# A change to a kernel

A Trainium2 kernel in Tile. Each change is traced through the code before it is run; then its result is given, and at the end why.

## The inputs

From the reference program:

~~~python
D_MODEL = 1024
BATCH = 1
SEQ = 256
DEPTH = 2
N_A_LAYERS = DEPTH // 2
N_B_LAYERS = DEPTH - N_A_LAYERS
HGRN_EXPAND = 128
HGRN_HEADS = D_MODEL // HGRN_EXPAND
HGRN_DK = HGRN_EXPAND
HGRN_DV = D_MODEL // HGRN_HEADS
HGRN_D_KEY = HGRN_HEADS * HGRN_DK
HGRN_D_VAL = HGRN_HEADS * HGRN_DV
HGRN_CHUNK = 64
NSA_HEADS = 16
NSA_KV_HEADS = 4
NSA_GROUP = NSA_HEADS // NSA_KV_HEADS
NSA_HEAD_DIM = D_MODEL // NSA_HEADS
NSA_Q_WIDTH = NSA_HEADS * NSA_HEAD_DIM
N_BRANCH = 3
CMP_BLOCK = 32
CMP_STRIDE = 16
CMP_HIDDEN = 256
SEL_BLOCK = 64
N_SELECT = 16
WINDOW = 512
Q_BLOCK = 128
ROPE_THETA = 10000.0
FFN_HIDDEN = -(-8 * D_MODEL // (3 * 256)) * 256
EPS = 1e-6
NEG_INF = -1e30
FORCE_SCORE = 1e9
kernel_name = 'yoco_hgrn2_nsa_hybrid'
_drawn_inputs = setup_inputs
def setup_inputs(seed: int = 0) -> dict:
    key = jax.random.key(seed)
    ks = jax.random.split(key, 24)
    D = D_MODEL
    def nrm(k, shape, scale):
        return jax.random.normal(k, shape, jnp.float32) * scale
    def gain(k, shape):
        return 1.0 + nrm(k, shape, 0.02)
    return {
        'x': nrm(ks[0], (BATCH, SEQ, D), 1.0),
        'c': nrm(ks[1], (BATCH, D), 1.0),
        'ada_w': nrm(ks[2], (2 * DEPTH, D, 3 * D), 0.5 * D ** -0.5),
        'ada_b': nrm(ks[3], (2 * DEPTH, 3 * D), 0.02),
        'norm_mix': gain(ks[4], (DEPTH, D)),
        'norm_ffn': gain(ks[5], (DEPTH, D)),
        'hgrn_w_in': nrm(ks[6], (N_A_LAYERS, D, 2 * HGRN_D_KEY + 2 * HGRN_D_VAL), D ** -0.5),
        'hgrn_lower_bounds': nrm(ks[7], (N_A_LAYERS, HGRN_D_KEY), 0.5),
        'hgrn_out_norm': gain(ks[8], (N_A_LAYERS, HGRN_DV)),
        'hgrn_w_out': nrm(ks[9], (N_A_LAYERS, HGRN_D_VAL, D), HGRN_D_VAL ** -0.5),
        'kv_ada_w': nrm(ks[10], (D, 2 * D), 0.5 * D ** -0.5),
        'kv_ada_b': nrm(ks[11], (2 * D,), 0.02),
        'kv_norm': gain(ks[12], (D,)),
        'nsa_w_kv': nrm(ks[13], (D, 2 * N_BRANCH * NSA_KV_HEADS * NSA_HEAD_DIM), D ** -0.5),
        'nsa_k_norm': gain(ks[14], (N_BRANCH, NSA_HEAD_DIM)),
        'cmp_pos': nrm(ks[15], (2, CMP_BLOCK, NSA_HEAD_DIM), 0.1),
        'cmp_w1': nrm(ks[16], (2, CMP_BLOCK * NSA_HEAD_DIM, CMP_HIDDEN), (CMP_BLOCK * NSA_HEAD_DIM) ** -0.5),
        'cmp_w2': nrm(ks[17], (2, CMP_HIDDEN, NSA_HEAD_DIM), CMP_HIDDEN ** -0.5),
        'nsa_w_q': nrm(ks[18], (N_B_LAYERS, D, NSA_Q_WIDTH + N_BRANCH * NSA_HEADS), D ** -0.5),
        'nsa_q_norm': gain(ks[19], (N_B_LAYERS, NSA_HEAD_DIM)),
        'nsa_w_out': nrm(ks[20], (N_B_LAYERS, NSA_Q_WIDTH, D), NSA_Q_WIDTH ** -0.5),
        'ffn_w_in': nrm(ks[21], (DEPTH, D, 2 * FFN_HIDDEN), D ** -0.5),
        'ffn_w_out': nrm(ks[22], (DEPTH, FFN_HIDDEN, D), FFN_HIDDEN ** -0.5),
    }
def setup_inputs(seed=0):
    import zlib
    import numpy as np
    out = dict(_drawn_inputs(seed))
    spreads = {}
    factors = {'norm_mix': 8.0,
     'norm_ffn': 6.905,
     'hgrn_out_norm': 8.0,
     'kv_ada_b': 8.0,
     'kv_norm': 24.347,
     'nsa_k_norm': 23.483,
     'cmp_pos': 26.454,
     'nsa_q_norm': 23.612}
    for name, (base, spread) in spreads.items():
        noise = np.random.default_rng([zlib.crc32(name.encode()), seed]).standard_normal(out[name].shape)
        drawn = base * np.exp(spread * noise) if base else spread * noise
        out[name] = __import__('jax').numpy.asarray(drawn.astype(out[name].dtype))
    for name, factor in factors.items():
        out[name] = (out[name] * factor).astype(out[name].dtype)
    return out
~~~

## The kernel

This version passes the check below. Parts that the changes do not touch are left out, as marked.

~~~python
from contextlib import ExitStack
import numpy as np
import concourse.bacc as bacc
import concourse.bass as bass
import concourse.tile as tile
from concourse import mybir
from concourse.bass_utils import run_bass_kernel_spmd
F32 = mybir.dt.float32
F32R = mybir.dt.float32r
BF16 = mybir.dt.bfloat16
U32 = mybir.dt.uint32
I32 = mybir.dt.int32
AF = mybir.ActivationFunctionType
ALU = mybir.AluOpType
AX = mybir.AxisListType
PSUM = bass.MemoryType.PSUM
P = 128
S = 256
D = 1024
KD = 8
FH = 2816
NF = FH // P
CH = 2048
RAW = 4
DEFER = 3
XBUFS = 14
XMOD, XOFF = 5, 9
PTS = 3
QACT, KACT = 0x0F, 0xF0
CSTK = 7
PRI = {"gates": -100, "av": 10, "res": 60, "rot": -15, "fh": 60}
EPS = 1e-6
NEG = -1e30
LEVELS = (1, 2, 4, 8, 16, 32, 64, 128)
LOW = (1, 2, 4, 8, 16)
ON_PE = ("s1", "g0", "g2", "s3")
def _ada_ss(l):
    return [("pe_ss" if f"s{l}" in ON_PE else "ada_ss", l, i) for i in range(8)]
def _ada_g(l):
    return [("pe_g" if f"g{l}" in ON_PE else "ada_g", l, i) for i in range(4)]
ORDER = {
# ... lines 42 to 52 left out
def _insert(main, extra, at):
    out, j = [], 0
    for i, c in enumerate(main + [None]):
        while j < len(at) and at[j] <= i:
            out.append(extra[j])
            j += 1
        if c is not None:
            out.append(c)
    assert j == len(extra)
    return out
# ... lines 63 to 90 left out
SCHED = schedule()
COLS = {}
# ... lines 93 to 98 left out
NCOLS = _o
CST = {}
_o = 0
for _n, _w in (("ident", 128), ("bd64", 128), ("cos", 256), ("sin", 256), ("caus", 256),
               ("cmpb", 32), ("cmpm", 32), ("m_d", 32), ("m_l", 80), ("bm4", 4), ("bm8", 8), ("sel", 32)):
    CST[_n] = (_o, _o + _w)
    _o += _w
NCST = _o
def constants():
    c = np.zeros((P, NCST), np.float32)
    def put(n, a):
        c[:, CST[n][0]:CST[n][1]] = a.reshape(P, -1)
    put("ident", np.eye(P, dtype=np.float32))
    p = np.arange(P)
    put("bd64", (p[:, None] // 64 == p[None, :] // 64).astype(np.float32) / 64)
    ex = np.arange(0, 64, 2, dtype=np.float32) / np.float32(64)
    inv = np.float32(1) / np.power(np.float64(10000), ex.astype(np.float64)).astype(np.float32)
    ang = (np.arange(S, dtype=np.float32)[:, None] * inv[None, :]).astype(np.float64)
    put("cos", np.cos(ang).astype(np.float32).T[p % 32])
    put("sin", np.sin(ang).astype(np.float32).T[p % 32] * np.where(p % 64 < 32, -1, 1)[:, None].astype(np.float32))
    caus = np.zeros((P, 2, P), np.float32)
    caus[:, 1] = np.where(p[None, :] <= p[:, None], 0.0, NEG)
    put("caus", caus)
    t = p[:, None] + 128 * np.arange(2)[None, :]
    cc = np.arange(16)
    vis = (cc * 16 + 31 <= t[:, :, None]) & (cc < 15)
    put("cmpb", np.where(vis, 0.0, NEG).astype(np.float32))
    put("cmpm", vis.astype(np.float32))
    loc = p % 32
    put("m_d", (loc[:, None] == np.arange(32)[None, :]).astype(np.float32))
    ml = np.zeros((P, 5, 16), np.float32)
    for i, b in enumerate(LOW):
        j = np.arange(16)
        blk = j // b
        ml[:, i] = (loc[:, None] // (2 * b) == blk[None, :]) & (loc[:, None] % (2 * b) < b)
    put("m_l", ml)
    put("bm4", (p[:, None] // 32 == np.arange(4)[None, :]).astype(np.float32))
    put("bm8", (p[:, None] // 16 == np.arange(8)[None, :]).astype(np.float32))
    sel = np.zeros((P, 32), np.float32)
    sel[p, p // 64] = 1.0 / 64
    put("sel", sel)
    return c
def row_constants():
    r = np.zeros((P, 4, P), np.float32)
    for m in range(4):
        for h in range(2):
            r[32 * m + h, m, 64 * h:64 * h + 64] = 1.0
    return r.reshape(P, 4 * P)
def first(name):
    def wrap(f):
        def g(self, *a, **k):
            n = PRI.get(name, 0)
            if not n:
                return f(self, *a, **k)
            with self.tc.high_priority(offset=n):
                return f(self, *a, **k)
        return g
    return wrap
class K:
    def __init__(self, ctx, tc, a, stop=None):
        self.ctx, self.tc, self.nc, self.a, self.stop = ctx, tc, tc.nc, a, stop
    def pool(self, name, bufs=1, space=None):
        kw = dict(name=name, bufs=bufs)
        if space is not None:
            kw["space"] = space
        return self.ctx.enter_context(self.tc.tile_pool(**kw))
    def build(self):
# ... lines 166 to 172 left out
        crow = self.tp.tile([P, D], F32, tag="junk", bufs=1, name="crow")
        nc.scalar.dma_start(crow[0:1], self.a["crow"])
        self.x = self.cp.tile([P, KD, S], F32, name="x")
        for h in range(2):
            nc.sync.dma_start(self.x[:, 4 * h:4 * h + 4], self.a["x"][:, 4 * h:4 * h + 4])
        self.cols = self.cp.tile([P, NCOLS], F32, name="cols")
        nc.scalar.dma_start(self.cols, self.a["cols"])
        self.cst = self.cp.tile([P, NCST], F32, name="cst")
        nc.scalar.dma_start(self.cst[:, :P], self.a["cst"][:, :P])
        self.oneD = self.cp.tile([P, 1], F32, name="oneD")
        nc.vector.memset(self.oneD, 1.0 / D)
        self.ones = self.cp.tile([P, P], F32, name="ones")
        nc.vector.memset(self.ones, 1.0)
        self.zero = self.cp.tile([P, P], BF16, name="zero")
        nc.vector.memset(self.zero, 0.0)
        self.eps = self.cp.tile([P, 1], F32, name="eps")
# ... lines 189 to 199 left out
        self.crep = self.cp.tile([P, D], F32, name="crep")
# ... lines 201 to 205 left out
        self.b1 = self.cp.tile([P, 112], F32, name="b1")
        nc.vector.tensor_scalar_add(self.b1, self.cols[:, lo:lo + 112], 1.0)
        cc = self.cp.tile([P, 8], F32, name="cc")
        self.act(cc, self.col("c"), AF.Silu)
        self.c32 = self.cp.tile([P, 8, 32], F32, name="c32")
# ... lines 211 to 221 left out
    def dump(self):
        self.nc.sync.dma_start(self.a["out"], self.x)
    def col(self, n, i=None):
        lo, hi = COLS[n]
        if i is not None:
            return self.cols[:, lo + i:lo + i + 1]
        return self.cols[:, lo:hi]
    def c(self, n):
        lo, hi = CST[n]
        return self.cst[:, lo:hi]
    def issue(self, n):
        n = min(n, len(SCHED), min(self.held, default=n) + RAW)
        while self.n_dma < n:
            t = self.rawp.tile([P, CH], F32, tag="raw", name=f"raw{self.n_dma}")
            c = CH // 2 if SCHED[self.n_dma][0] == "half" else CH
            self.nc.sync.dma_start(t[:, :c], self.a["w"][self.n_dma, :, :c])
            self.raw[self.n_dma] = t
            self.n_dma += 1
    def process(self):
# ... lines 241 to 246 left out
        if kind in ("lin", "half"):
            ws = []
            for h in range(1 if kind == "half" else 2):
# ... lines 250 to 253 left out
                wh = pool.tile([P, c], F32R, tag="wh", name=f"wh{n}_{h}")
                wl = pool.tile([P, c], F32R, tag="wl", name=f"wl{n}_{h}")
# ... lines 256 to 267 left out
    def fetch(self, name, i, ahead=1):
        while len(self.ready) < 1 + ahead and self.n_proc < len(SCHED):
            if SCHED[self.n_proc][0] == "raw" and self.ready:
                break
            self.process()
        r = self.ready.pop(0)
        assert r[:2] == (name, i), (r[:2], name, i)
        return r[2]
    def fetch_raw(self, name, i):
        while (name, i) not in self.rawready:
            self.process()
        return self.rawready.pop((name, i))
    def release_raw(self, n):
        self.held.remove(n)
        self.issue(self.n_proc + RAW)
    def ada_tiles(self, l):
        if l not in self.mraw:
            self.mraw[l] = self.cp.tile([P, 24], F32, name=f"mod{l}")
            self.mods[("A*", l)] = self.cp.tile([P, 8], F32, name=f"modA{l}")
        return self.mraw[l], self.mods[("A*", l)], self.col("kv_ada_b" if l == "kv" else f"ada_b{l}")
    def gain(self, l):
        return {0: "norm_mix0", 1: "norm_ffn0", 2: "norm_mix1", 3: "norm_ffn1", "kv": "kv_norm"}[l]
    def bias1(self, l):
        n = 24 * l if l != "kv" else 96
        return self.b1[:, n:n + 16]
    def ada(self, kind, l, i, t):
        nc = self.nc
        m, A, bias = self.ada_tiles(l)
        c0, c1 = (i, 8 + i) if kind == "ada_ss" else (16 + 2 * i, 17 + 2 * i)
        for h, c in enumerate((c0, c1)):
            junk = self.tp.tile([P, D], F32, tag="junk", bufs=1, name="junk")
# ... lines 299 to 312 left out
    def ada_pe(self, kind, l, i, t):
# ... lines 314 to 316 left out
        if i == 0:
            self.aps = self.pp.tile([P, 512], F32, tag="ada", bufs=1, name=f"adaps{kind}{l}")
# ... lines 319 to 327 left out
        m, A, bias = self.ada_tiles(l)
        nb = q // P
        sm = self.tp.tile([P, 512], F32, tag="junk", bufs=1, name="adasm")
        nc.scalar.copy(sm[:, :q], self.aps[:, :q])
        pt = self.m_tile([P, 4, P], "adat")
# ... lines 333 to 344 left out
    def adas(self, n):
        while n and SCHED[self.n_proc][0].startswith(("pe", "ada")):
            self.process()
            n -= 1
    def need(self, key):
        while key not in self.mods:
            self.process()
        return self.mods[key]
    def act(self, out, in_, func, **kw):
        nc = self.nc
        want = 18 if func == AF.Silu else 6
        if want != self.aset:
            load = nc.scalar.add_instruction(mybir.InstLoadActFuncSet(
                act_func_set_id=want, name=nc.get_next_instruction_name(), engine=nc.scalar.engine, ins=[], outs=[]))
            for i in self.aphase:
                self.after(load, i)
            self.aset, self.aload, self.aphase = want, load, []
        r = nc.scalar.activation(out, in_, func, **kw)
        self.after(r, self.aload)
        self.aphase.append(r)
    def after(self, later, earlier):
        self.tc.add_manual_dep(later.ins, earlier.ins.name, mybir.DependencyInfo(
            mybir.DependencyClass.NoSync, mybir.DependencyReason.DATA), reason="activation tables")
    def rsqrt_cols(self, v, n, tag):
        nc = self.nc
        y = self.tp.tile([P, n], F32, tag=tag + "y", name=tag + "y")
        t = self.tp.tile([P, n], F32, tag=tag + "t", name=tag + "t")
        nc.vector.tensor_scalar(y.bitcast(I32), v.bitcast(I32), 1, None, op0=ALU.logical_shift_right)
        nc.vector.tensor_scalar(y.bitcast(I32), y.bitcast(I32), -1, 0x5F3759DF, op0=ALU.mult, op1=ALU.add)
        for _ in range(3):
            nc.vector.tensor_tensor(t, y, y, op=ALU.mult)
            nc.vector.scalar_tensor_tensor(t, t, -0.5, v, op0=ALU.mult, op1=ALU.mult)
            nc.vector.scalar_tensor_tensor(y, t, 1.5, y, op0=ALU.add, op1=ALU.mult)
        return y
    def rsqrt(self, v, shape, tag):
        nc = self.nc
        n = shape[0]
        y = self.tp.tile(shape, F32, tag=tag + "y", bufs=1, name=tag + "y")
        self.act(y, v, AF.Ln, bias=self.eps[:n])
        self.act(y, y, AF.Exp, scale=-0.5)
        t = self.tp.tile(shape, F32, tag=tag + "t", bufs=1, name=tag + "t")
# ... lines 386 to 388 left out
        r = self.tp.tile(shape, F32, tag=tag + "r", bufs=1, name=tag + "r")
        nc.vector.tensor_tensor(r, t, y, op=ALU.mult)
        return r
    def sigmoid(self, out, v, shape):
        nc = self.nc
        t = self.s2.tile(shape, F32, tag="sg", bufs=1, name="sg")
        nc.vector.tensor_scalar_min(t, v, 0.0)
        self.act(t, t, AF.Exp)
        nc.scalar.activation(out, v, AF.Abs)
        self.act(out, out, AF.Exp, scale=-1.0)
        nc.vector.tensor_scalar_add(out, out, 1.0)
        nc.vector.reciprocal(out, out)
        nc.vector.tensor_tensor(out, out, t, op=ALU.mult)
    def split(self, hi, lo, v):
        self.nc.scalar.copy(hi, v)
        self.nc.vector.tensor_tensor(lo, v, hi.bitcast(F32), op=ALU.subtract)
    def mm3(self, ps, wh, wl, hh, hl, first, last):
        mm = self.nc.tensor.matmul
        mm(ps, lhsT=wh, rhs=hh, start=first, stop=False)
        mm(ps, lhsT=wh, rhs=hl, start=False, stop=False)
        mm(ps, lhsT=wl, rhs=hh, start=False, stop=last)
    def acc_tile(self, name):
        return self.pp.tile([P, 2, 256], F32, tag="acc", bufs=3, name=name)
    def m_tile(self, shape, name):
        return self.pp.tile(shape, F32, tag="m", bufs=4, name=name)
    def gemm(self, ps, w, hh, hl, n=256):
        for k in range(len(w)):
            self.mm3(ps, w[k][0], w[k][1], hh[:, k, :n], hl[:, k, :n], k == 0, k == len(w) - 1)
    def tiles(self, w):
        return [(w[0][:, e * P:(e + 1) * P], w[1][:, e * P:(e + 1) * P]) for e in range(8)]
    def h_tiles(self, which):
        hh = self.hp.tile([P, KD, 258], F32R, tag=f"hh{which}", name=f"hh{which}")
        hl = self.hp.tile([P, KD, 258], F32R, tag=f"hl{which}", name=f"hl{which}")
        return hh, hl
    def set_shift(self, hh, hl, l):
        nc = self.nc
        sh = self.need(("shift", l)).rearrange("p (k o) -> p k o", o=1)
        z = self.zero[:, :8].rearrange("p (k o) -> p k o", o=1)
        nc.vector.tensor_copy(hh[:, :, 256:257], sh)
        nc.vector.tensor_tensor(hl[:, :, 256:257], sh, hh[:, :, 256:257].bitcast(F32), op=ALU.subtract)
        nc.vector.tensor_copy(hh[:, :, 257:258], z)
        nc.vector.tensor_copy(hl[:, :, 257:258], z)
    def scale_chunk(self, hh, hl, x, m, A):
        nc = self.nc
        nc.scalar.activation(hh[:, m, :256], x[:, m], AF.Identity, scale=A[:, m:m + 1])
        nc.vector.scalar_tensor_tensor(hl[:, m, :256], x[:, m], A[:, m:m + 1], hh[:, m, :256].bitcast(F32),
                                       op0=ALU.mult, op1=ALU.subtract)
    def stat(self, x, m):
        nc = self.nc
        sq = self.tp.tile([P, S], F32, tag="sq", name="sq")
        nc.scalar.activation(sq, x[:, m], AF.Square)
        if m == 0:
            self.ssum = sq
        else:
            nsum = self.tp.tile([P, S], F32, tag="ssum", name="ssum")
            nc.vector.tensor_tensor(nsum, self.ssum, sq, op=ALU.add)
            self.ssum = nsum
    def first_stat(self):
        nc = self.nc
        sq = self.hp.tile([P, KD * 258], F32, tag="hh1", name="sqs")[:, :KD * S].rearrange("p (k s) -> p k s", k=KD)
        mean = self.tp.tile([P, 2, P], F32, tag="dg", bufs=1, name="mean")[:, 0]
# ... lines 450 to 461 left out
        y = self.tp.tile([P, S], F32, tag="sq", name="fy")
        t = self.tp.tile([P, S], F32, tag="sq", name="ft")
# ... lines 464 to 468 left out
        self.rstd = self.cp.tile([P, S], F32, tag="rstd", bufs=2, name="rstd")
        nc.vector.tensor_tensor(self.rstd, t, y, op=ALU.mult)
    def stat_end(self, ps=None):
# ... lines 472 to 477 left out
        v = self.tp.tile([P, 2], F32, tag="nv", name="nv")
        nc.vector.tensor_scalar_add(v, ps, EPS)
        r = self.rsqrt_cols(v, 2, "n")
        dg = self.tp.tile([P, 2, P], F32, tag="dg", bufs=1, name="dg")
# ... lines 482 to 485 left out
        self.rstd = self.cp.tile([P, S], F32, tag="rstd", bufs=2, name="rstd")
        nc.scalar.copy(self.rstd.rearrange("p (a b) -> p a b", a=2), pb)
    def full_chunk(self, hh, hl, m, A, sh, pool):
        nc = self.nc
        t = pool.tile([P, S], F32, tag="t0", name="t0")
        nc.vector.scalar_tensor_tensor(t, self.x[:, m], A[:, m:m + 1], self.rstd, op0=ALU.mult, op1=ALU.mult)
        self.last_hh = nc.scalar.activation(hh[:, m, :256], t, AF.Identity, bias=sh[:, m:m + 1])
        nc.vector.scalar_tensor_tensor(hl[:, m, :256], t, sh[:, m:m + 1], hh[:, m, :256].bitcast(F32),
                                       op0=ALU.add, op1=ALU.subtract)
    def full_pair(self, which, l, xr, pool, on_act):
        nc = self.nc
        hh, hl = self.h_tiles(which)
        A, sh = self.need(("A", l)), self.need(("shift", l))
        for m in range(KD):
            t = pool.tile([P, S], F32, tag="t0", name="t0")
            if on_act >> m & 1:
                nc.scalar.activation(t, xr[:, m], AF.Identity, scale=A[:, m:m + 1], bias=sh[:, m:m + 1])
            else:
                nc.vector.tensor_scalar(t, xr[:, m], A[:, m:m + 1], sh[:, m:m + 1], op0=ALU.mult, op1=ALU.add)
            self.split(hh[:, m, :256], hl[:, m, :256], t)
        return hh, hl
    @first("fh")
    def full_h(self, which, l, pool):
        hh, hl = self.h_tiles(which)
        A, sh = self.need(("A", l)), self.need(("shift", l))
        for m in range(KD):
            self.full_chunk(hh, hl, m, A, sh, pool)
        return hh, hl
    n_def = -1
    def gemm_deferred(self, ws, h, pool, name, ub=2):
        nc = self.nc
        u = pool.tile([P, 2, S], F32, tag="u", bufs=ub, name="u")
        sw = pool.tile([P, 2], F32, tag="sw", bufs=4, name="sw")
        for m in range(2):
            self.n_def = (self.n_def + 1) % 6
            if self.n_def < 3:
                ps = self.pp.tile([P, 512], F32, tag="acc", bufs=3, name=f"{name}_{m}")
            elif self.n_def == 3:
                ps = self.pp.tile([P, 512], F32, tag="ada", bufs=1, name=f"{name}_{m}")
# ... lines 525 to 531 left out
    def residual(self, ps, m, gate, nxt):
        nc = self.nc
        xn = self.x
        nc.vector.scalar_tensor_tensor(xn[:, m], ps, gate[:, m:m + 1], xn[:, m], op0=ALU.mult, op1=ALU.add)
        if nxt is None:
            nc.sync.dma_start(self.a["out"][:, m], xn[:, m])
            return
        hh, hl, A = nxt
        self.scale_chunk(hh, hl, xn, m, A)
        self.stat(xn, m)
    def end_residual(self, nxt):
        if nxt is not None:
            self.stat_end()
    def next_h(self, which, l):
        hh, hl = self.h_tiles(which)
        self.set_shift(hh, hl, l)
        return hh, hl, self.need(("A", l))
    def hgrn(self):
# ... lines 550 to 552 left out
        with self.tc.tile_pool(name="hg", bufs=1) as gp, self.tc.tile_pool(name="hg2", bufs=2) as g2:
# ... lines 554 to 556 left out
            pf.append(self.pp.tile([P, 2, 256], F32, tag="ada", bufs=1, name="f3"))
# ... lines 558 to 568 left out
            q = gp.tile([P, 8, S], F32, name="q")
            v = [gp.tile([P, 2, 512], F32, tag=f"v{i}", name=f"v{i}") for i in range(2)]
            s0 = self.hp.tile([P, KD * 258], F32, tag="hh1", name="s0")
            s1 = self.hp.tile([P, KD * 258], F32, tag="hl1", name="s1")
# ... lines 573 to 582 left out
            def values_in(n):
                ps = self.acc_tile(f"hg_i{n}")
                self.gemm_tok(ps, (hh, hl), self.fetch("hg_i", n))
                nc.scalar.copy(v[n // 2][:, :, 256 * (n % 2):256 * (n % 2) + 256], ps)
            def gate_in(n):
                ws = self.fetch("hg_g", n)
                ps = self.acc_tile(f"hg_g{n}")
                for m in range(2):
                    self.gemm(ps[:, m], self.tiles(ws[m]), hh, hl)
                return ps
            def gate_act(n, g):
                gg = g2.tile([P, 2, S], F32, tag="g", name=f"g{n}")
                self.act(gg, g, AF.Silu)
                return gg
            def gate_out(n, gg, oh, ol):
                nc.vector.tensor_tensor(gg, q[:, 2 * n:2 * n + 2], gg, op=ALU.mult)
                self.split(oh[:, 2 * n:2 * n + 2, :256], ol[:, 2 * n:2 * n + 2, :256], gg)
# ... lines 600 to 626 left out
    def gemm_tok(self, ps, h, ws):
        nc = self.nc
        for tt in range(2):
            ts = slice(tt * P, tt * P + P)
            for k in range(KD):
                wh, wl = (t[:, 256 * (k % 4):256 * (k % 4) + 256] for t in ws[k // 4])
                nc.tensor.matmul(ps[:, tt], lhsT=h[0][:, k, ts], rhs=wh, start=k == 0, stop=False)
                nc.tensor.matmul(ps[:, tt], lhsT=h[0][:, k, ts], rhs=wl, start=False, stop=False)
                nc.tensor.matmul(ps[:, tt], lhsT=h[1][:, k, ts], rhs=wh, start=False, stop=k == KD - 1)
    def hgrn_decays(self, fs, qs, g2):
        nc = self.nc
        rfs, Xs = {}, {}
        for i, f in fs.items():
            L = g2.tile([P, 2, S], F32, tag="L", bufs=1, name=f"L{i}")
# ... lines 641 to 643 left out
            rf = g2.tile([P, 2, 2, S], F32, tag="rf", name=f"rf{i}")
# ... lines 645 to 648 left out
        def blk(t, b, half):
            return t.rearrange("p h s -> p (h s)").rearrange("p (n two b) -> p n two b", two=2, b=b)[:, :, half, :]
        def new(i, l):
            if l in (6, 7):
                Xs[i][l] = self.xslots[2 * (i % 2) + l - 6]
            else:
                Xs[i][l] = g2.tile([P, 2, S], F32, tag="X", bufs=XBUFS, name=f"X{i}_{l}")
            return Xs[i][l]
        for i, rf in rfs.items():
            self.act(new(i, 8), rf[:, 0], AF.Exp)
        for l, b in enumerate(LEVELS):
            n = S // b
            for i, rf in rfs.items():
                R, F = rf[:, 0], rf[:, 1]
                X = new(i, l)
# ... lines 664 to 667 left out
                    def end(half):
                        return blk(F, b, half)[:, :, b - 1:b].to_broadcast([P, n, b])
# ... lines 670 to 673 left out
    def hgrn_scores(self, X, q, g2, i):
        nc = self.nc
        psl = self.m_tile([P, 4, 112], f"psl{i}")
        psu = self.m_tile([P, 4, P], f"psu{i}")
        psx = self.m_tile([P, 2, P], f"psx{i}")
        for h in range(2):
            for tt in range(2):
                ht = h * 2 + tt
                base = tt * P
                for j in range(4):
                    s = slice(base + 32 * j, base + 32 * j + 32)
                    nc.tensor.matmul(psl[32 * j:32 * j + 32, ht, 0:32], lhsT=X[8][:, h, s], rhs=q[:, h, s],
                                     start=True, stop=True, tile_position=(0, 32 * j))
                for l, b in enumerate(LOW):
                    for j in range(4):
                        s = slice(base + 32 * j, base + 32 * j + 32)
                        r = X[l][:, h, s].rearrange("p (n two b) -> p n two b", two=2, b=b)[:, :, 1, :]
                        nc.tensor.matmul(psl[32 * j:32 * j + 32, ht, 32 + 16 * l:48 + 16 * l],
                                         lhsT=X[l][:, h, s], rhs=r, start=True, stop=True,
                                         tile_position=(0, 32 * j))
                u = psu[:, ht]
                nc.tensor.matmul(u, lhsT=self.zero, rhs=self.zero, start=True, stop=False)
                nc.tensor.matmul(u[0:64, 64:128], lhsT=X[6][:, h, base:base + 64],
                                 rhs=X[6][:, h, base + 64:base + 128], start=False, stop=False)
                for j in (0, 64):
                    nc.tensor.matmul(u[j:j + 32, j + 32:j + 64], lhsT=X[5][:, h, base + j:base + j + 32],
                                     rhs=X[5][:, h, base + j + 32:base + j + 64], start=False, stop=False,
                                     tile_position=(0, j))
                nc.tensor.matmul(u[:, 0:2], lhsT=self.zero, rhs=self.zero[:, 0:2], start=False, stop=True)
            nc.tensor.matmul(psx[:, h], lhsT=X[7][:, h, 0:P], rhs=X[7][:, h, P:2 * P], start=True, stop=True)
        ab = g2.tile([P, 4, 32], F32, tag="ab", name=f"ab{i}")
        nc.vector.tensor_tensor(ab, psl[:, :, 0:32], self.c("m_d")[:, None, :].to_broadcast([P, 4, 32]), op=ALU.mult)
        ml = self.c("m_l").rearrange("p (l j) -> p l j", l=5)
        for l, b in enumerate(LOW):
            dst = ab.rearrange("p a (n two b) -> p a n two b", two=2, b=b)[:, :, :, 1, :]
            n = 16 // b
            msk = ml[:, l].rearrange("p (n b) -> p n b", b=b)[:, None].to_broadcast([P, 4, n, b])
            src = psl[:, :, 32 + 16 * l:48 + 16 * l].rearrange("p a (n b) -> p a n b", b=b)
            nc.vector.copy_predicated(dst, msk.bitcast(U32), src)
        A = g2.tile([P, 6, P], F32, tag="A", bufs=4, name=f"A{i}")
        bm = self.c("bm4")[:, None, :, None].to_broadcast([P, 4, 4, 32])
        a4 = A[:, 0:4].rearrange("p a (j t) -> p a j t", j=4)
        nc.vector.tensor_tensor(a4, ab[:, :, None, :].to_broadcast([P, 4, 4, 32]), bm, op=ALU.mult)
        nc.vector.tensor_tensor(A[:, 0:4], A[:, 0:4], psu, op=ALU.add)
        nc.scalar.copy(A[:, 4:6], psx)
        return A
    def hgrn_values(self, ns, As, v, g2, q):
        nc = self.nc
        pvs = []
        ss = g2.tile([P, 2, 4], F32, tag="oss", name=f"oss{ns[0]}")
        for a, i in enumerate(ns):
            A = As[i]
            ps = self.m_tile([P, 4, P], f"hgpv{i}")
            pvs.append(ps)
            for h in range(2):
                vs = slice((2 * a + h) * P, (2 * a + h) * P + P)
                nc.tensor.matmul(ps[:, 2 * h], lhsT=A[:, 2 * h], rhs=v[:, 0, vs], start=True, stop=True)
                nc.tensor.matmul(ps[:, 2 * h + 1], lhsT=A[:, 4 + h], rhs=v[:, 0, vs], start=True, stop=False)
                nc.tensor.matmul(ps[:, 2 * h + 1], lhsT=A[:, 2 * h + 1], rhs=v[:, 1, vs], start=False, stop=True)
            o = g2.tile([P, 4, P], F32, tag="o", bufs=1, name=f"osq{i}")
            for e in range(4):
                nc.scalar.activation(o[:, e], ps[:, e], AF.Square, accum_out=ss[:, a, e:e + 1])
        nc.vector.tensor_scalar(ss, ss, 1.0 / 128, EPS, op0=ALU.mult, op1=ALU.add)
        r = self.rsqrt_cols(ss.rearrange("p a e -> p (a e)"), 8, "o")
        for a, i in enumerate(ns):
            o = g2.tile([P, 4, P], F32, tag="o", bufs=1, name=f"o{i}")
            nc.vector.tensor_tensor(o, pvs[a], r[:, 4 * a:4 * a + 4, None].to_broadcast([P, 4, P]), op=ALU.mult)
            pt = self.m_tile([P, 2, 2, P], f"hgt{i}")
            for e in range(4):
                nc.tensor.transpose(pt[:, e // 2, e % 2], o[:, e], self.c("ident"))
            nc.scalar.activation(q[:, 2 * i:2 * i + 2].rearrange("p h (t s) -> p h t s", t=2), pt, AF.Identity,
                                 scale=self.col("out_norm"))
    def ffn(self, l):
        nc = self.nc
        with self.tc.tile_pool(name=f"ff{l}", bufs=1) as fp, self.tc.tile_pool(name=f"ft{l}", bufs=2) as tp, \
                self.tc.tile_pool(name=f"xp{l}", bufs=2) as self.xp:
            gh = fp.tile([P, NF, S], F32R, name="gh")
            gl = fp.tile([P, NF, S], F32R, name="gl")
            h = None
            for j in range(NF):
                ws = self.fetch(f"ffn_in{l}", j, ahead=2)
                s = tp.tile([P, S], F32, tag="fs", name="fs")
                gg = tp.tile([P, S], F32, tag="fg", name="fg")
# ... lines 757 to 791 left out
    def raw_heads(self, ps, name):
        u = self.s2.tile([P, 2, S], F32, tag="hu", bufs=2, name=f"hu{name}")
        self.nc.scalar.copy(u, ps)
        sq = self.s2.tile([P, 2, S], F32, tag="hsq", bufs=2, name=f"hsq{name}")
        self.nc.scalar.activation(sq, ps, AF.Square)
        return u, sq
    @first("rot")
    def rotate(self, u, gain, swap, kr, name):
        nc = self.nc
        us = self.s2.tile([P, 2, S], F32, tag="us", bufs=2, name=f"us{name}")
        for b in range(4):
            d, e = 32 * b, 32 * (b ^ 1)
            nc.scalar.dma_start(us[d:d + 32], u[e:e + 32])
        cs = self.c("cos")[:, None, :].to_broadcast([P, 2, S])
        sn = self.c("sin")[:, None, :].to_broadcast([P, 2, S])
        nc.vector.scalar_tensor_tensor(kr, u, gain, cs, op0=ALU.mult, op1=ALU.mult)
        nc.vector.scalar_tensor_tensor(us, us, swap, sn, op0=ALU.mult, op1=ALU.mult)
        nc.vector.tensor_tensor(kr, kr, us, op=ALU.add)
    def head_norm(self, pairs, kr, gain=None, kn=None):
# ... lines 811 to 815 left out
                nc.tensor.matmul(ps[e:e + 32], lhsT=self.c("sel"), rhs=sq[:, m], start=True, stop=True,
                                 tile_position=(0, e))
        r = self.rsqrt(ps, [P, S], "hr")
        rh, rl = (self.tp.tile([P, S], F32R, tag=f"hr{e}", bufs=1, name=f"hr{e}") for e in "yt")
        self.split(rh, rl, r)
        for i, (u, _) in enumerate(pairs):
            pb = self.m_tile([P, 2, S], "hb")
            for m in range(2):
                w = self.rsel[:, (2 * i + m) * P:(2 * i + m + 1) * P]
                nc.tensor.matmul(pb[:, m], lhsT=w, rhs=rh, start=True, stop=False)
                nc.tensor.matmul(pb[:, m], lhsT=w, rhs=rl, start=False, stop=True)
            nc.vector.tensor_tensor(kr[i], kr[i], pb, op=ALU.mult)
            if kn is not None:
                nc.vector.scalar_tensor_tensor(kn[i], u, gain, pb, op0=ALU.mult, op1=ALU.mult)
    def nsa(self):
        nc = self.nc
        with self.tc.tile_pool(name="ns", bufs=1) as sp, self.tc.tile_pool(name="ns2", bufs=2) as s2, \
                ExitStack() as self.late:
            self.sp, self.s2 = sp, s2
            self.PC, self.Pt = {}, {}
            self.rsel = sp.tile([P, 4 * P], F32R, name="rsel")
            rsel = s2.tile([P, 2, S], F32, tag="hsq", bufs=2, name="rselr").rearrange("p a b -> p (a b)")
            nc.sync.dma_start(rsel, self.a["rsel"])
            nc.scalar.copy(self.rsel, rsel)
            self.w2 = sp.tile([P, 2, 2, 64], F32, name="w2")
            nc.sync.dma_start(self.w2, self.a["w2"])
            def proj(name, i, h):
                ws = self.fetch(name, i, ahead=0)
                ps = self.acc_tile(f"{name}{i}")
                for m in range(2):
                    self.gemm(ps[:, m], self.tiles(ws[m]), h[0], h[1])
                return ps
            KR = sp.tile([P, 2, 2, S], F32, name="KR")
            V = sp.tile([P, 2, 2, 256], F32, name="V")
            self.KR, self.V = KR, V
            Dt = [sp.tile([P, 16, 64], F32, tag=f"D{i}", name=f"D{i}") for i in range(2)]
            with self.tc.tile_pool(name="nsk", bufs=1) as sk:
# ... lines 853 to 856 left out
                for br in range(2):
                    sw, u = self.gemm_deferred(self.fetch("kv", 2 + 2 * br), self.h, sk, f"k{br}", 3)
                    sq = s2.tile([P, 2, S], F32, tag="hsq", bufs=2, name=f"hsqk{br}")
                    hu = s2.tile([P, 2, S], F32, tag="hu", bufs=2, name=f"huk{br}")
# ... lines 861 to 864 left out
                xr = sk.tile([P, KD, S], F32, name="xr")
# ... lines 866 to 875 left out
            self.s3 = self.late.enter_context(self.tc.tile_pool(name="nsp", bufs=2 * PTS))
            self.QR = sp.tile([P, 8, S], F32, name="QR")
            self.QN, self.O = {}, None
            qq = {}
            def query(i):
                qq[i] = self.raw_heads(proj("nq", i, hq), f"q{i}")
                self.rotate(qq[i][0], self.col("q_norm"), self.col("q_swap"), self.QR[:, 2 * i:2 * i + 2], f"q{i}")
            def query_norm(g):
                self.QN[g] = sp.tile([P, 4, S], F32, tag=f"D{g}", name=f"QN{g}")
                self.head_norm([qq.pop(2 * g), qq.pop(2 * g + 1)],
                               [self.QR[:, 4 * g + 2 * i:4 * g + 2 * i + 2] for i in range(2)],
                               self.col("q_norm"), [self.QN[g][:, 2 * i:2 * i + 2] for i in range(2)])
            def values(br):
                ps = self.acc_tile(f"v{br}")
                self.gemm_tok(ps, hk, self.fetch("kv", 3 + 2 * br, ahead=0))
                nc.scalar.copy(V[:, :, br], ps)
# ... lines 892 to 924 left out
    def pt_tile(self, name):
        return self.s2.tile([P, 384], F32, tag="PT", bufs=5, name=name)
    def cmp_blocks(self, sw, u, kind, Dt, pool):
        nc = self.nc
        Z = pool.tile([P, 4, P], F32, tag="Z", bufs=1, name=f"Z{kind}")
# ... lines 930 to 941 left out
        for half in range(2):
# ... lines 943 to 949 left out
        for half in range(2):
# ... lines 951 to 966 left out
    def cmp_tail(self, hid):
        nc, tp, sp = self.nc, self.tp, self.sp
        pt = self.m_tile([P, 2, P], "hidt")
# ... lines 970 to 978 left out
        wd = self.pt_tile("wd")[:, :256].rearrange("p (m a b) -> p m a b", m=2, a=2)
        nc.vector.tensor_copy(wd, self.w2[:, 0][:, :, None, :].to_broadcast([P, 2, 2, 64]))
        ps = self.m_tile([P, 64], "kc")
        for mt in range(2):
            nc.tensor.matmul(ps, lhsT=wd[:, mt].rearrange("p a b -> p (a b)"), rhs=hk[:, mt],
                             start=mt == 0, stop=mt == 1)
        sq = self.tp.tile([P, S], F32, tag="sq", name="kcsq")[:, :64]
        nc.scalar.activation(sq, ps, AF.Square)
        pv = self.m_tile([P, 64], "kcms")
        nc.tensor.matmul(pv, lhsT=self.c("bd64"), rhs=sq, start=True, stop=True)
        r = self.rsqrt(pv, [P, 64], "kr")
        nc.vector.scalar_tensor_tensor(r, ps, self.col("k_norm", 0), r, op0=ALU.mult, op1=ALU.mult)
        self.KC = sp.tile([P, 2, 2, 16], F32, name="KC")
        nc.gpsimd.memset(self.KC, 0.0)
        rv = r.rearrange("p (g k c) -> p g k c", g=2, k=2)
        for half in range(2):
            s = slice(64 * half, 64 * half + 64)
            nc.vector.tensor_copy(self.KC[s, :, half], rv[s, :, half])
        self.VC = sp.tile([P, 2, 8, 64], F32, name="VC")
        for g in range(2):
            po = self.m_tile([P, 64], "vc")
            for mt in range(2):
                nc.tensor.matmul(po, lhsT=hv[g][:, mt].rearrange("p a b c -> p (a b c)"), rhs=self.w2[:, 1, mt],
                                 start=mt == 0, stop=mt == 1)
            nc.vector.tensor_tensor(self.VC[:, g], po[:, None, :].to_broadcast([P, 8, 64]),
                                    self.c("bm8")[:, :, None].to_broadcast([P, 8, 64]), op=ALU.mult)
    @first("gates")
    def gates(self, hq):
        nc, tp, sp = self.nc, self.tp, self.sp
        ps = self.acc_tile("gates")[:, 0]
        self.gemm(ps, self.tiles(self.fetch("ng", 0, ahead=0)[0]), hq[0], hq[1])
        u = self.pt_tile("gu")[:, :S]
        nc.scalar.copy(u, ps)
        pt = self.m_tile([P, 2, P], "gt")
        for tt in range(2):
            nc.tensor.transpose(pt[:, tt], u[:, tt * P:(tt + 1) * P], self.c("ident"))
        G = sp.tile([P, 2, 48], F32, name="G")
        self.sigmoid(G, pt[:, :, 0:48], [P, 2, 48])
        self.G = G.rearrange("p t (j h b) -> p t j h b", j=8, h=2)
    def cmp_softmax(self, g):
        nc, tp, s2 = self.nc, self.tp, self.s2
        ps = self.m_tile([P, 2, 8, 16], "cs")
        for tt in range(2):
            for jj in range(4):
# ... lines 1023 to 1025 left out
        s = s2.tile(sh, F32, tag="cs", bufs=1, name="css")
        mb = self.c("cmpb").rearrange("p (t o c) -> p t o c", t=2, o=1).to_broadcast(sh)
        mm = self.c("cmpm").rearrange("p (t o c) -> p t o c", t=2, o=1).to_broadcast(sh)
        nc.vector.tensor_tensor(s, ps, mb, op=ALU.add)
        mx = s2.tile([P, 2, 8, 1], F32, tag="cmx", bufs=1, name="cmx")
        nc.vector.tensor_reduce(mx[:, :, :, 0], s, axis=AX.X, op=ALU.max)
        nc.vector.tensor_tensor(s, s, mx.to_broadcast(sh), op=ALU.subtract)
        self.act(s, s, AF.Exp, scale=0.125)
        nc.vector.tensor_reduce(mx[:, :, :, 0], s, axis=AX.X, op=ALU.add)
        nc.vector.reciprocal(mx, mx)
        gt = self.G[:, :, 4 * g:4 * g + 4, :, 0].rearrange("p t j h -> p t (j h)")
        nc.vector.tensor_tensor(mx[:, :, :, 0], mx[:, :, :, 0], gt, op=ALU.mult)
        nc.vector.tensor_tensor(s, s, mm, op=ALU.mult)
        nc.vector.tensor_tensor(s, s, mx.to_broadcast(sh), op=ALU.mult)
        pt = self.m_tile([P, 2, P], "pct")
        for tt in range(2):
            nc.tensor.transpose(pt[:, tt], s[:, tt].rearrange("p a c -> p (a c)"), self.c("ident"))
        self.PC[g] = self.sp.tile([P, 2, P], F32, name=f"PC{g}")
        nc.vector.tensor_copy(self.PC[g], pt)
    def attend_scores(self, j):
        nc, s2 = self.nc, self.s2
        g = j // 4
        mx = s2.tile([P, 8], F32, tag="mx", name="mx")
        sm = s2.tile([P, 8], F32, tag="sm", name="sm")
        Pt = [self.s3.tile([P, 2, 384], F32, tag="Pt", name=f"Pt{j}_{h}") for h in range(2)]
        self.Pt[j] = Pt
        cs = self.c("caus")
        for tt, (o, n) in enumerate(((0, P), (P, S))):
            for half in range(2):
                hs = slice(64 * half, 64 * half + 64)
                ps = self.m_tile([P, 2, n], f"s{tt}")
                nc.tensor.matmul(ps, lhsT=self.QR[hs, j, tt * P:tt * P + P], rhs=self.KR[hs, g, :, 0:n],
                                 start=True, stop=True)
                for br in range(2):
                    i = half * 4 + br * 2 + tt
                    nc.vector.tensor_tensor_reduce(out=Pt[half][:, br, o:o + n], in0=ps[:, br], in1=cs[:, S - n:],
                                                   scale=1.0, scalar=-3e38, op0=ALU.add, op1=ALU.max,
                                                   accum_out=mx[:, i:i + 1])
        nm = s2.tile([P, 8], F32, tag="nm", name="nm")
        nc.vector.tensor_scalar_mul(nm, mx, -0.125)
        for half in range(2):
            for br in range(2):
                for tt, (o, n) in enumerate(((0, P), (P, S))):
                    i = half * 4 + br * 2 + tt
                    self.act(Pt[half][:, br, o:o + n], Pt[half][:, br, o:o + n], AF.Exp, scale=0.125,
                                         bias=nm[:, i:i + 1], accum_out=sm[:, i:i + 1])
        cf = s2.tile([P, 2, 2, 2], F32, tag="cf", name="cf")
        nc.vector.reciprocal(cf.rearrange("p a b c -> p (a b c)"), sm)
        for tt in range(2):
            nc.vector.tensor_tensor(cf[:, :, :, tt], cf[:, :, :, tt], self.G[:, tt, j, :, 1:3], op=ALU.mult)
        for half in range(2):
            for br in range(2):
                for tt, (o, n) in enumerate(((0, P), (P, S))):
                    nc.vector.tensor_scalar_mul(Pt[half][:, br, o:o + n], Pt[half][:, br, o:o + n],
                                                cf[:, half, br, tt:tt + 1])
    @first("av")
    def attend_values(self, j):
        nc, s2 = self.nc, self.s2
        g = j // 4
        Pt = self.Pt.pop(j)
        PT = {}
        for half in range(2):
            for br in range(2):
                PT[half, br] = self.pt_tile(f"PT{j}_{half}{br}")
                pt = self.pp.tile([P, 3, P], F32, tag="acc", bufs=3, name="ptt")
                for e in range(3):
                    nc.tensor.transpose(pt[:, e], Pt[half][:, br, e * P:(e + 1) * P], self.c("ident"))
                d = PT[half, br].rearrange("p (e t) -> p e t", e=3)
                if half == 0 and br == 0:
                    nc.vector.tensor_copy(d, pt)
                else:
                    nc.scalar.copy(d, pt)
        po = self.m_tile([P, S], "po")
        for half in range(2):
            hs = slice(64 * half, 64 * half + 64)
            kv = 2 * g + half
            o = po[hs]
            tpos = (0, 64 * half)
            nc.tensor.matmul(o, lhsT=self.VC[:, g, (j % 4) * 2 + half], rhs=self.PC[g].rearrange("p a b -> p (a b)"),
                             start=True, stop=False, tile_position=tpos)
            for br in range(2):
                v = self.V[:, :, br, 64 * kv:64 * kv + 64]
                nc.tensor.matmul(o, lhsT=v[:, 0], rhs=PT[half, br][:, 0:S], start=False, stop=False,
                                 tile_position=tpos)
                nc.tensor.matmul(o[:, P:S], lhsT=v[:, 1], rhs=PT[half, br][:, S:384], start=False, stop=br == 1,
                                 tile_position=tpos)
        self.split(self.O[0][:, j, :256], self.O[1][:, j, :256], po)
def _kt(w):
    return w.reshape(-1, P, w.shape[1]).transpose(1, 0, 2)
def head_order():
    return [[8 * (j // 4) + 4 * half + j % 4 for half in range(2)] for j in range(8)]
def pack(inp):
    f = {k: np.asarray(v) for k, v in inp.items()}
    ho = head_order()
    hcols = np.concatenate([np.arange(64) + 64 * h for pair in ho for h in pair])
    hin = f["hgrn_w_in"][0]
    parts = {}
    def linear(name, w, tok=()):
        t = _kt(w)
        for i in range(w.shape[1] // 256):
            c = t[:, :, 256 * i:256 * i + 256]
            if i not in tok:
                c = c.reshape(P, KD, 2, P).transpose(0, 2, 1, 3)
            parts[("lin", name, i)] = c.reshape(P, CH)
# ... lines 1130 to 1161 left out
        for half in range(2):
            parts[("raw", "w1", 2 * half + kind)] = t[:, 8 * half:8 * half + 8].reshape(P, CH)
    cols = np.zeros((P, NCOLS), np.float32)
    def put(n, a):
        cols[:, COLS[n][0]:COLS[n][1]] = a
    put("c", f["c"][0].reshape(8, P).T)
# ... lines 1168 to 1195 left out
def body(tc, a, stop=None):
    with ExitStack() as ctx:
        K(ctx, tc, a, stop).build()
def kernel(**inputs):
# ... lines 1200 to 1202 left out
    for n, v in arrays.items():
        feed[f"in_{n}"] = v
        a[n] = nc.dram_tensor(f"in_{n}", v.shape, F32, kind="ExternalInput").ap()
    a["out"] = nc.dram_tensor("out_0", (P, KD, S), F32, kind="ExternalOutput").ap()
# ... lines 1207 to 1212 left out
~~~

## The check

Each version is built for the chip and then run in the instruction-level simulator with its race detector on. The run must end, and the outputs must be finite and agree with the reference within bounds. A version can fail by a data race, a semaphore race, a deadlock, NaN or inf, wrong values, a read of memory that it has not written, or a refusal by the build. The simulator fills memory that was never written with NaN and refuses most reads of bytes that still belong to an earlier tile. Tile gives a tile its slot at its first write; tiles of one tag take their slots in the order in which the code first writes them, while other ready work may be reordered; a deadlock over slots is found when the kernel is built.

## Change 1, to the kernel above

~~~diff
--- before.py
+++ after.py
@@ -100,7 +100,7 @@
 CST = {}
 _o = 0
 for _n, _w in (("ident", 128), ("bd64", 128), ("cos", 256), ("sin", 256), ("caus", 256),
-               ("cmpb", 32), ("cmpm", 32), ("m_d", 32), ("m_l", 80), ("bm4", 4), ("bm8", 8), ("sel", 32)):
+               ("cmpb", 32), ("cmpm", 32), ("m_d", 32), ("m_l", 80), ("bm4", 4), ("bm2", 2), ("sel", 32)):
     CST[_n] = (_o, _o + _w)
     _o += _w
 NCST = _o
@@ -133,7 +133,7 @@
         ml[:, i] = (loc[:, None] // (2 * b) == blk[None, :]) & (loc[:, None] % (2 * b) < b)
     put("m_l", ml)
     put("bm4", (p[:, None] // 32 == np.arange(4)[None, :]).astype(np.float32))
-    put("bm8", (p[:, None] // 16 == np.arange(8)[None, :]).astype(np.float32))
+    put("bm2", (p[:, None] // 16 % 2 == np.arange(2)[None, :]).astype(np.float32))
     sel = np.zeros((P, 32), np.float32)
     sel[p, p // 64] = 1.0 / 64
     put("sel", sel)
@@ -692,14 +692,12 @@
                                          lhsT=X[l][:, h, s], rhs=r, start=True, stop=True,
                                          tile_position=(0, 32 * j))
                 u = psu[:, ht]
-                nc.tensor.matmul(u, lhsT=self.zero, rhs=self.zero, start=True, stop=False)
                 nc.tensor.matmul(u[0:64, 64:128], lhsT=X[6][:, h, base:base + 64],
-                                 rhs=X[6][:, h, base + 64:base + 128], start=False, stop=False)
+                                 rhs=X[6][:, h, base + 64:base + 128], start=True, stop=True)
                 for j in (0, 64):
                     nc.tensor.matmul(u[j:j + 32, j + 32:j + 64], lhsT=X[5][:, h, base + j:base + j + 32],
-                                     rhs=X[5][:, h, base + j + 32:base + j + 64], start=False, stop=False,
+                                     rhs=X[5][:, h, base + j + 32:base + j + 64], start=True, stop=True,
                                      tile_position=(0, j))
-                nc.tensor.matmul(u[:, 0:2], lhsT=self.zero, rhs=self.zero[:, 0:2], start=False, stop=True)
             nc.tensor.matmul(psx[:, h], lhsT=X[7][:, h, 0:P], rhs=X[7][:, h, P:2 * P], start=True, stop=True)
         ab = g2.tile([P, 4, 32], F32, tag="ab", name=f"ab{i}")
         nc.vector.tensor_tensor(ab, psl[:, :, 0:32], self.c("m_d")[:, None, :].to_broadcast([P, 4, 32]), op=ALU.mult)
@@ -714,7 +712,8 @@
         bm = self.c("bm4")[:, None, :, None].to_broadcast([P, 4, 4, 32])
         a4 = A[:, 0:4].rearrange("p a (j t) -> p a j t", j=4)
         nc.vector.tensor_tensor(a4, ab[:, :, None, :].to_broadcast([P, 4, 4, 32]), bm, op=ALU.mult)
-        nc.vector.tensor_tensor(A[:, 0:4], A[:, 0:4], psu, op=ALU.add)
+        for p, n, t in ((0, 64, 64), (0, 32, 32), (64, 32, 96)):
+            nc.scalar.copy(A[p:p + n, 0:4, t:t + n], psu[p:p + n, :, t:t + n])
         nc.scalar.copy(A[:, 4:6], psx)
         return A
     def hgrn_values(self, ns, As, v, g2, q):
@@ -832,7 +831,7 @@
         with self.tc.tile_pool(name="ns", bufs=1) as sp, self.tc.tile_pool(name="ns2", bufs=2) as s2, \
                 ExitStack() as self.late:
             self.sp, self.s2 = sp, s2
-            self.PC, self.Pt = {}, {}
+            self.OC, self.Pt = {}, {}
             self.rsel = sp.tile([P, 4 * P], F32R, name="rsel")
             rsel = s2.tile([P, 2, S], F32, tag="hsq", bufs=2, name="rselr").rearrange("p a b -> p (a b)")
             nc.sync.dma_start(rsel, self.a["rsel"])
@@ -994,14 +993,14 @@
         for half in range(2):
             s = slice(64 * half, 64 * half + 64)
             nc.vector.tensor_copy(self.KC[s, :, half], rv[s, :, half])
-        self.VC = sp.tile([P, 2, 8, 64], F32, name="VC")
+        self.VC = sp.tile([P, 2, 2, 64], F32, name="VC")
         for g in range(2):
             po = self.m_tile([P, 64], "vc")
             for mt in range(2):
                 nc.tensor.matmul(po, lhsT=hv[g][:, mt].rearrange("p a b c -> p (a b c)"), rhs=self.w2[:, 1, mt],
                                  start=mt == 0, stop=mt == 1)
-            nc.vector.tensor_tensor(self.VC[:, g], po[:, None, :].to_broadcast([P, 8, 64]),
-                                    self.c("bm8")[:, :, None].to_broadcast([P, 8, 64]), op=ALU.mult)
+            nc.vector.tensor_tensor(self.VC[:, g], po[:, None, :].to_broadcast([P, 2, 64]),
+                                    self.c("bm2")[:, :, None].to_broadcast([P, 2, 64]), op=ALU.mult)
     @first("gates")
     def gates(self, hq):
         nc, tp, sp = self.nc, self.tp, self.sp
@@ -1040,8 +1039,17 @@
         pt = self.m_tile([P, 2, P], "pct")
         for tt in range(2):
             nc.tensor.transpose(pt[:, tt], s[:, tt].rearrange("p a c -> p (a c)"), self.c("ident"))
-        self.PC[g] = self.sp.tile([P, 2, P], F32, name=f"PC{g}")
-        nc.vector.tensor_copy(self.PC[g], pt)
+        PC = self.sp.tile([P, 2, P], F32, tag="PC", name=f"PC{g}")
+        nc.vector.tensor_copy(PC, pt)
+        self.OC[g] = self.sp.tile([P, 4, S], F32, tag="OC", name=f"OC{g}")
+        vc = self.VC[:, g].rearrange("p h d -> p (h d)")
+        po = [self.m_tile([P, 2, S], f"oc{e}") for e in range(2)]
+        for jj in (0, 2, 1, 3):
+            r = slice(32 * jj, 32 * jj + 32)
+            nc.tensor.matmul(po[jj // 2][:, jj % 2], lhsT=vc[r], rhs=PC[r].rearrange("p a b -> p (a b)"),
+                             start=True, stop=True, tile_position=(32 * jj, 0))
+        for e in range(2):
+            nc.scalar.copy(self.OC[g][:, 2 * e:2 * e + 2], po[e])
     def attend_scores(self, j):
         nc, s2 = self.nc, self.s2
         g = j // 4
@@ -1101,15 +1109,15 @@
             kv = 2 * g + half
             o = po[hs]
             tpos = (0, 64 * half)
-            nc.tensor.matmul(o, lhsT=self.VC[:, g, (j % 4) * 2 + half], rhs=self.PC[g].rearrange("p a b -> p (a b)"),
-                             start=True, stop=False, tile_position=tpos)
             for br in range(2):
                 v = self.V[:, :, br, 64 * kv:64 * kv + 64]
-                nc.tensor.matmul(o, lhsT=v[:, 0], rhs=PT[half, br][:, 0:S], start=False, stop=False,
+                nc.tensor.matmul(o, lhsT=v[:, 0], rhs=PT[half, br][:, 0:S], start=br == 0, stop=False,
                                  tile_position=tpos)
                 nc.tensor.matmul(o[:, P:S], lhsT=v[:, 1], rhs=PT[half, br][:, S:384], start=False, stop=br == 1,
                                  tile_position=tpos)
-        self.split(self.O[0][:, j, :256], self.O[1][:, j, :256], po)
+        oc = self.OC[g][:, j % 4]
+        nc.vector.tensor_tensor(oc, po, oc, op=ALU.add)
+        self.split(self.O[0][:, j, :256], self.O[1][:, j, :256], oc)
 def _kt(w):
     return w.reshape(-1, P, w.shape[1]).transpose(1, 0, 2)
 def head_order():
~~~

### Trace

1. The hunks in order.
- Constants: `bm8` (8 columns) becomes `bm2` (2 columns), `p // 16 % 2`; `sel` moves, `NCST` shrinks by 6.
- `hgrn_scores`: both zero matmuls into `psu` (tag `m`) go; three block matmuls become `start=True, stop=True`.
- `hgrn_scores`: the VectorE add of `psu` into `A` becomes three ScalarE copies.
- `nsa`: dict `PC` becomes `OC`.
- `cmp_tail`: `VC` shrinks to `[P, 2, 2, 64]`, masked by `bm2`.
- `cmp_softmax`: tags `PC` and `OC` in pool `ns`; two `m` tiles `oc0`, `oc1`; four row-tiled matmuls; two copies.
- `attend_values`: the compressed matmul goes, `start=br == 0`, `po` is added into `OC[g][:, j % 4]`.

2. Constants. Offsets come from the loop and `self.c` looks up by name, so `sel` follows. The lines that load the rest of `cst` are left out. The one printed use of `bm8` is replaced.

3. Does anything read unwritten `psu`? Per `ht` the matmuls write rows 0:64 × columns 64:128, rows 0:32 × 32:64, rows 64:96 × 96:128. The copies `(p, n, t)` read (0,64,64): rows 0:64, columns 64:128; (0,32,32): rows 0:32, columns 32:64; (64,32,96): rows 64:96, columns 96:128. The three sets match exactly, for all four `ht`.

4. Written-bits in `psu`. The tile is 4×128×4 = 2048 bytes, one bank. Each `start=True` clears bits on its quadrants. The Trainium skill, "PSUM — Partial Sum Buffer", states that only the bits are cleared and the data stays. Every matmul here is its own group, so nothing accumulates afterwards.

5. Is copy equal to the old add? `a4` is `ab * bm4`: row quadrant `p // 32` is non-zero only in column block `j = p // 32`. The copied blocks are (quadrants 0,1; blocks 2,3), (0; 1), (2; 3), all off the diagonal, where `a4` holds zero. Overwriting zero gives the sum. Elsewhere the old `psu` was zero. The VectorE write and ScalarE writes of `A` are overlapping accesses to one tile, which Tile orders. Starts 0 and 64 with 64 or 32 partitions, PSUM to SBUF, fp32.

6. Compressed values. Old: `VC[p, g, a] = po[p] * (p // 16 == a)`, contracted over 128 rows with `PC[g]`, whose rows are `(a c)`, `a = 2*jj + half`. So half `half` of pair `jj` sums rows `16a..16a+15`. New: rows `32jj..32jj+31`, `lhsT` columns `(h d)`, masked by `p // 16 % 2 == h`. For `jj = 0`: `h = 0` takes rows 0..15, `h = 1` rows 16..31; for `jj = 3`: rows 96..111 and 112..127. Output partition `64h + d` equals the old `po[hs]`. Shapes: `lhsT` [32,128], `rhs` [32,256], output [128,256]. `OC[g][:, 2e + jj % 2]` is index `jj`, read as `j % 4`. The arithmetic is unchanged.

7. Banks of the four row-tiled matmuls. Each `po[e]` is 2×256×4 = 2048 bytes, one bank. The order `(0, 2, 1, 3)` gives:
- jj=0: row tile 0, `po[0][:, 0]`
- jj=2: row tile 64, `po[1][:, 0]`
- jj=1: row tile 32, `po[0][:, 1]`
- jj=3: row tile 96, `po[1][:, 1]`
All write 128 partitions. Row tiles 0 and 32 share the bank of `po[0]`, row tiles 64 and 96 that of `po[1]`, on every quadrant.

8. Does anything keep jj=0 and jj=1 apart? The columns are disjoint (0:256 and 256:512), so no data dependence joins them. Their inputs `PC` and `VC` are both ready at the same moment. Tile gives two TensorE instructions into one bank queue order only. The Trainium skill, "TensorE: Matmul & The Clock Gate", states that matmuls start and end in program order, but that those on distinct row groups run at the same time, starting about 4 ns apart. The interleaved jj=2 sits on a third row group, so it delays jj=1 by a few nanoseconds, while jj=0 streams 256 columns. The PSUM page states that different row tiles may not write one bank at once, that software must synchronise them, and that such a pair raises the collision error. No wait stands between these lines. This is a bank conflict, for jj=0/1 and again for jj=2/3, at g=0 and g=1.

9. Does `attend_scores` show such a pair to be harmless? Its row tiles 0 and 64 each get a fresh `m_tile` per `half`, hence separate banks. It avoids the pattern and gives no cover to step 8.

10. Slots of tag `m` (`bufs=4`). `pt` is released by the copy into `PC`, before `po[0]` is first written. `ps` is released after the add into `s`. Two slots suffice, and both are freed by the copies. What else holds `m` slots at that point lies in `nsa`, lines left out.

11. Tags `PC` and `OC` with `bufs=1`. `PC1` needs `PC0` released, which follows the four matmuls. `OC1` is first written by a ScalarE copy and needs `OC0` released, after `attend_values(0..3)`. If `cmp_softmax(1)` is traced before those, `po[0]` and `po[1]` hold two `m` slots meanwhile, and `attend_values` needs one more for its `po`; `attend_scores` frees its tiles one by one. With two slots left a cycle is possible but not shown. The call order is left out of `nsa`. A build deadlock stays open as a lesser risk.

12. Space in `ns`, per partition. Old: `VC` 4096, two `PC` 2048, total 6144. New: `VC` 1024, `PC` 1024, `OC` 4×256×4 = 4096, total 6144. No growth.

13. `attend_values` group. half=0, br=0: first matmul `start=True` writes rows 0:64, columns 0:256, clearing quadrants 0,1; the next adds on columns 128:256; br=1 adds on both. half=1 clears only quadrants 2,3, after the first group has ended. The add takes one PSUM input and updates `oc` in place; each `j % 4` slice is written by the copy first and updated once. `split` then reads SBUF, legal for both engines.

14. Weighing. Steps 3 to 6 and 13 close: values are preserved and nothing unwritten is read. Step 11 leaves a possible deadlock that depends on unprinted order. Step 8 holds in the printed lines on every schedule: two row tiles write one PSUM bank with only queue order between them. The forecast is a race report at `po[0][:, 1]` in `cmp_softmax(0)`.

Verdict before the run: it fails with a data race (chance of passing: 22 in 100).

### Result

The version failed with a data race.

~~~text
PsumBankConflict: PSUM bank conflict (core 0): PE WRITE(oc0_5634) and the earlier PE WRITE(oc0_5634) both use PSUM bank 0, partitions 0-31, and nothing orders them: the earlier instruction is PE instruction #3661 and engine PE is only synchronized with PE instructions through #3653. PSUM collision: two Tensor Engine matmuls from different row tiles (stationary operands at SBUF partitions 0 and 32, tiling mode 32x128) write the same PSUM bank quadrant (partitions 0-127 and 0-127) without ordering. The PE array runs different row tiles of one tiling mode concurrently; on trn2 this is NRT error 1004 (PSUM_COLLISION) at 4 or more fp32 columns per matmul and silently wrong sums at 1-2 columns.
Prior Instruction I-5636 :  PE Matmult wait:S[DVE_49]>=701 out=[dt.float32@oc0_5634_set:[[512, 128], [1, 256]]] in=[dt.float32@PC0_5631_set:[[256, 32], [1, 256]], dt.float32@VC_5450_set:[[256, 32], [1, 128]]] start_tensor_calc=True stop_tensor_calc=True tile_size=(32, 128) tile_position=(0, 0) 
Current Instruction I-5638 :  PE Matmult out=[dt.float32@oc0_5634_set+256:[[512, 128], [1, 256]]] in=[dt.float32@PC0_5631_set+8192:[[256, 32], [1, 256]], dt.float32@VC_5450_set+8192:[[256, 32], [1, 128]]] start_tensor_calc=True stop_tensor_calc=True tile_size=(32, 128) tile_position=(32, 0)  update:S[PE_49]+=10
~~~

## Trying a fix

Step 8 found this: I-5636 (row tile 0) and I-5638 (row tile 32, `oc0_5634_set+256`) are `jj` 0 and 1 in `po[0]`, bank 0, ordered by queue only. Each row tile needs its own bank; storage for `OC[g]` must let four copies drain without awaiting `attend_values`.

~~~diff
--- before.py
+++ after.py
@@ -1042,13 +1042,12 @@
         PC = self.sp.tile([P, 2, P], F32, tag="PC", name=f"PC{g}")
         nc.vector.tensor_copy(PC, pt)
-        self.OC[g] = self.sp.tile([P, 4, S], F32, tag="OC", name=f"OC{g}")
+        self.OC[g] = self.sp.tile([P, 4, S], F32, tag=f"D{g}", name=f"OC{g}")
         vc = self.VC[:, g].rearrange("p h d -> p (h d)")
-        po = [self.m_tile([P, 2, S], f"oc{e}") for e in range(2)]
-        for jj in (0, 2, 1, 3):
+        for jj in range(4):
+            po = self.m_tile([P, S], f"oc{jj}")
             r = slice(32 * jj, 32 * jj + 32)
-            nc.tensor.matmul(po[jj // 2][:, jj % 2], lhsT=vc[r], rhs=PC[r].rearrange("p a b -> p (a b)"),
+            nc.tensor.matmul(po, lhsT=vc[r], rhs=PC[r].rearrange("p a b -> p (a b)"),
                              start=True, stop=True, tile_position=(32 * jj, 0))
-        for e in range(2):
-            nc.scalar.copy(self.OC[g][:, 2 * e:2 * e + 2], po[e])
+            nc.scalar.copy(self.OC[g][:, jj], po)
     def attend_scores(self, j):
         nc, s2 = self.nc, self.s2
~~~

Four live `m` tiles never share a bank, and a reused slot waits for a ScalarE copy. `OC[g]` takes the 4096-byte slot of `QN[g]`, so `OC1` no longer waits for `OC0` and space falls by 4096 bytes. The risk is a left-out read of `QN[g]` after `cmp_softmax(g)`, which could deadlock; its only likely reader is the left-out score matmul there. A pass is likely. Chance of passing: 86 in 100.

The patched version passed the check.

The pass confirms that separate `m` tiles remove the bank conflict and that the `D{g}` slot works here; the patched version was not run on a chip. It cures the fault. A wait between two row tiles that write one bank would also have met the rule, so a bank for each was not the only way. Reusing the `QN[g]` slot rested on left-out readers, and no run tested it apart from the new loop, so its need is not shown. The cost is up to four `m` slots instead of two, and `OC[g]` now waits for the last read of `QN[g]`.

## Why change 1 failed

The rule comes from the Trainium skill, "PSUM — Partial Sum Buffer": different row tiles may not write one bank at the same time, and software must synchronise them. Before the change the compressed matmul contracted over all 128 rows, one row tile. A chip would be harmed too: the page reports error 1004 from 4 fp32 columns per matmul, and these write 256 (not run on a chip).

The trace in hindsight. The forecast was right. Step 8 decided it, on the bank table of step 7. Steps 2, 10 and 11 rested on left-out lines. The failing version was built, so the deadlock doubted in step 11 did not arise with two `m` tiles and tags `PC` and `OC`; the patched version keeps tag `PC` and moves `OC[g]` to tag `D{g}`, and it also builds. Its pass bears out steps 3 to 6 and 13 in the simulator. The second pair, jj=2/3, does not appear in the printed message, and the patched version no longer has it.

To carry over. When a change adds matmuls with different row values in `tile_position`, list the PSUM bank and quadrants each one writes: two row tiles into one bank and quadrant with nothing to order them can collide even on disjoint columns, and issuing another row tile between them adds no wait.
